# A change to a kernel

A Trainium2 kernel in raw Bass. Each change is traced through the code before it is run; then its result is given, and at the end why.

## The inputs

From the reference program:

~~~python
D_MODEL = 1024
BATCH = 1
SEQ = 256
DEPTH = 2
N_MIXERS = 2
N_A = (DEPTH + 1) // 2
N_B = DEPTH // 2
EPS = 1e-6
M_HEADS = 8
M_DV = D_MODEL // M_HEADS
M_DK = M_DV // 2
M_CHUNK = 128
GATE_CAP = 15.0
A_IN = 2 * M_HEADS * M_DK + 2 * D_MODEL + 2 * M_HEADS
G_CHUNK = 128
G_FFN = 4 * D_MODEL
G_HALF = G_FFN // 2
G_GROUP = 128
G_GROUPS = G_HALF // G_GROUP
FFN_HIDDEN = 4 * D_MODEL
DEPTH_2 = 1
CHUNK = 64
Q_BLOCK = 128
ATT_HEADS = 8
ATT_HEAD_DIM = 64
ATT_WIDTH = ATT_HEADS * ATT_HEAD_DIM
IDX_HEADS = 8
IDX_DIM = 64
TOPK_MAX = 256
REL_BUCKETS = 32
REL_MAX_DIST = 1024
CONV_CH = 512
CONV_WIDTH = 31
N_BRANCH = 2
PEER_HEADS = 8
N_KEYS = 128
N_EXPERTS = N_KEYS * N_KEYS
PEER_QDIM = 256
PEER_HALF = PEER_QDIM // 2
PEER_TOPK = 16
PEER_TOKEN_BLOCK = 128
PLE_DIM = 256
IN_WIDTHS = (ATT_WIDTH, ATT_WIDTH, ATT_WIDTH, IDX_HEADS * IDX_DIM, IDX_DIM, IDX_HEADS, 2 * CONV_CH, N_BRANCH * D_MODEL)
_drawn_inputs = setup_inputs
def setup_inputs(seed=0):
    out = dict(first_inputs(seed))
    for name, value in second_inputs(seed + 1).items():
        if name != "x":
            out[name + "_2"] = value
    return out
def setup_inputs(seed=0):
    import zlib
    import numpy as np
    out = dict(_drawn_inputs(seed))
    spreads = {}
    factors = {'b_b_in': 3.69,
     'b_ln_b': 4.771,
     'rel_bias_2': 3.916,
     'b_gate_2': 7.805,
     'q_norm_g_2': 6.201,
     'k_norm_g_2': 6.072,
     'conv_b_2': 3.092,
     'conv_ln_b_2': 4.4,
     'ple_norm_g_2': 7.224}
    for name, (base, spread) in spreads.items():
        noise = np.random.default_rng([zlib.crc32(name.encode()), seed]).standard_normal(out[name].shape)
        drawn = base * np.exp(spread * noise) if base else spread * noise
        out[name] = __import__('jax').numpy.asarray(drawn.astype(out[name].dtype))
    for name, factor in factors.items():
        out[name] = (out[name] * factor).astype(out[name].dtype)
    return out
~~~

## The kernel

This version passes the check below. Parts that the changes do not touch are left out, as marked.

~~~python
from contextlib import ExitStack
import concourse.bass as bass
from concourse import mybir
ALU = mybir.AluOpType
ACT = mybir.ActivationFunctionType
F32 = mybir.dt.float32
F32R = mybir.dt.float32r
U32 = mybir.dt.uint32
AX_X = mybir.AxisListType.X
P = 128
TOK = 256
TT = TOK // P
D = 1024
DC = D // P
H = 8
DK, DV = 64, 128
# ... lines 17 to 32 left out
RING = 4
HALF = 2048
GBUF = 16
HEADS = 2
SLICE = HEADS * PK
# ... lines 38 to 45 stand in the diff
         "out")
WIDE = ("a_v", "a_o", "a_out", "b_v", "qkv", "out")
LONG = {"down0": 4, "down1": 4, "b_out": 2}
FEWER = {"down0": 2, "down1": 2, "b_out": 2, "att": 2, "conv": 2}
BLOCKS = [(name, FEWER.get(name, n)) for name, n in UNITS]
ADA = {"ada0a": (0, 0), "ada0b": (0, 4), "ada0c": (0, 6), "ada0d": (0, 8), "ada0e": (0, 10), "ada1a": (1, 0),
       "ada1b": (1, 2), "ada1c": (1, 4), "ada1d": (1, 8), "ada1e": (1, 10), "ada1f": (1, 6)}
# ... lines 53 to 63 left out
    out["end"] = at
    return out
# ... lines 66 to 72 stand in the diff
        if name in AHEAD:
            later, count = AHEAD[name]
# ... lines 75 to 78 left out
ORDER = ring_order()
RAW = {slot: h for h, slot in enumerate(ORDER)}
PAIRED = [RAW[name, 2 * i] for name, n in UNITS if name in COLUMNS for i in range(n)]
FIRST = ("a_qk", "up0", "b_u", "up1", "qi")
RAW_OF = [RAW[name, i] for name, n in UNITS if name in SPLIT for i in range(2 * n)]
X_SPLIT = ["norm0", "norm1", "norm2", "norm3", "norm4"]
X_MIXED = ["mix_a", "mix_c"]
POSTS = ["a_out", "down0", "b_out", "down1"]
def signal(name, i):
    units = {"down0": 4, "down1": 4, "b_out": 2, "att": 0.5, "conv": 0.5}.get(name, 1)
    halves = int(2 * units * (i + 1))
    if name in SPLIT:
        return "split_used", SPLIT0[name] + halves
    h = RAW[name, halves - 1]
    return f"raw_free{h % RING}", h // RING + 1
# ... lines 94 to 108 left out
        nb, s = divmod(j, 2 * parts)
# ... lines 110 to 121 left out
def build(nc, A, out):
    with ExitStack() as ctx:
# ... lines 124 to 128 left out
        def sb(name, shape, dt=F32):
            return ctx.enter_context(nc.sbuf_tensor(name, shape, dt))
        ring = sb("ring", [P, RING, HALF])
        modf = sb("mod", [P, 10 * D])
        xs = sb("xs", [P, TT, D])
        with ExitStack() as whole:
            arena = whole.enter_context(nc.sbuf_tensor("arena", [P, 12808], F32))
            ybuf = whole.enter_context(nc.sbuf_tensor("ybuf", [P, TT, D], F32))
            hT = whole.enter_context(nc.sbuf_tensor("hT", [P, DC, TOK], F32))
# ... lines 138 to 145 left out
        cB = sb("cB", [P, DC, P])
        with ExitStack() as dense:
            whi, wlo = [dense.enter_context(nc.sbuf_tensor(name, [P, 2, HALF], F32R)) for name in ("whi", "wlo")]
# ... lines 149 to 206 left out
        vtok = carve(arena, 2048, (TT, H, DV))
# ... lines 208 to 291 left out
        G = ctx.enter_context(nc.psum_tensor("G", [P, 2, 2, 512], F32))
# ... lines 293 to 296 left out
        raw_full = [sem(f"raw_full{i}") for i in range(RING)]
        raw_free = [sem(f"raw_free{i}") for i in range(RING)]
        hi_done, split_used = sem("hi_done"), sem("split_used")
        g_free = [sem("g_free0"), sem("g_free1")]
# ... lines 301 to 304 left out
        def block_done(eng, name, i):
            what, count = signal(name, i)
            eng.wait_ge(sem(what), count)
            return BLOCK0[name] + i
        def read_out(eng, name, i):
            b = BLOCK0[name] + i
            eng.wait_ge(g_free[b % 2], b // 2 + 1)
# ... lines 312 to 314 left out
        def Gc(b):
            return G[:, b, :, :].rearrange("p a (c n) -> p (a c) n", n=TOK)
# ... lines 317 to 319 left out
        def _(sp):
            sp.dma_start(ccol, A["c"]).then_inc(sem("l_c"), 16)
            for h, (name, j) in enumerate(ORDER):
                if h - RING in PAIRED:
                    sp.wait_ge(raw_free[(h + 1) % RING], (h - 3) // RING + 1)
                    sp.sem_inc(raw_free[h % RING], 1)
                if name in COLUMNS and RAW[name, j - j % 2] % RING == RING - 1:
                    j = j + 1 - 2 * (j % 2)
                if h >= RING:
                    sp.wait_ge(raw_free[h % RING], h // RING)
                dst = ring[:, h % RING, :]
                if name in LONG or name in WIDE:
                    dst = dst.rearrange("p (h n) -> p h n", h=2)
                sp.dma_start(dst, slot_source(A["wpack"], name, j)).then_inc(raw_full[h % RING], 16)
# ... lines 334 to 341 left out
        @block.gpsimd
# ... lines 343 to 353 stand in the diff
                    r = 2 * DC * (2 * l + k)
# ... lines 355 to 362 left out
            read_out(pool, "ada0a", 1)
# ... lines 364 to 376 left out
            pool.wait_ge(sem("rel_out"), 16)
# ... lines 378 to 388 stand in the diff
            for k in range(2):
# ... lines 390 to 401 stand in the diff
            pool.wait_ge(sem("dots_done"), 3)
# ... lines 403 to 425 left out
        def _(act):
# ... lines 427 to 431 left out
            made = [0]
            def split_high(q, raw):
                act.wait_ge(raw_full[raw % RING], 16 * (raw // RING + 1))
                if q >= 2:
                    act.wait_ge(split_used, q - 1)
                nc.scalar.activation(whi[:, q % 2, :], ring[:, raw % RING, :], ACT.Copy).then_inc(hi_done, 1)
            def split_one(name, unit, half):
                q = made[0]
                assert q == SPLIT0[name] + 2 * unit + half
                split_high(q, RAW_OF[q])
                made[0] += 1
            def split(name, unit):
                for half in range(2):
                    split_one(name, unit, half)
            def x_high(name):
                for g in range(4):
                    n = TURN0[name] + g
                    act.wait_ge(t_free[n % 2], n // 2 + 1)
                    nc.scalar.activation(hTh[:, 2 * g:2 * g + 2, :], hT[:, 2 * g:2 * g + 2, :],
                                         ACT.Copy).then_inc(sem("x_high"), 1)
            def mixed_high(name):
                for g in range(4):
                    n = TURN0[name] + g
                    act.wait_ge(t_ready, n + 1)
                    nc.scalar.activation(hTh[:, 2 * g:2 * g + 2, :].rearrange("p c n -> p (c n)"), T[:, n % 2, :],
                                         ACT.Copy).then_inc(sem("mixed_high"), 1)
            def norm(n):
# ... lines 459 to 464 left out
                else:
                    for t in range(TT):
                        act.wait_ge(sem(("x_begun", "x_ready")[t]), n)
# ... lines 468 to 474 stand in the diff
                for t in range(TT):
# ... lines 476 to 480 left out
                for t in range(TT):
                    nc.scalar.activation(ybuf[:, t, :], xs[:, t, :], ACT.Copy,
                                         scale=rstd[:, t:t + 1]).then_inc(sem("norm_xhat"), 1)
                split_one(FIRST[n], 0, 0)
                x_high(f"norm{n}")
                split_one(FIRST[n], 0, 1)
            def post(name):
                p, parts = POSTS.index(name), LONG.get(name, 0)
                def y_square(nb, t, b):
                    if p + nb:
                        act.wait_ge(sem("y_square"), 4 * p + 2 * nb + t - 1)
                    nc.scalar.activation(junk[:, 512 * t:512 * t + 512], G[:, b % 2, t, :], ACT.Square,
                                         accum_out=ssy[:, nb, t:t + 1]).then_inc(sem("y_square"), 1)
# ... lines 494 to 499 stand in the diff
                            act.wait_ge(sem("y_row"), 3 * p + 2)
# ... lines 501 to 506 left out
            def ffn(f):
                for u in range(8):
                    split(*((f"up{f}", u + 1) if u < 7 else (f"down{f}", 0)))
                    b = block_done(act, f"up{f}", u)
                    if u >= 2:
                        act.wait_ge(sem("f_low"), 8 * f + u - 1)
                    nc.scalar.activation(fsq[:, u % 2, :, :], Gc(b % 2), ACT.Relu).then_inc(g_free[b % 2], 1)
                    act.wait_ge(sem("f_square"), 8 * f + u + 1)
                    nc.scalar.activation(fhT[:, 4 * u:4 * u + 4, :], fsq[:, u % 2, :, :],
                                         ACT.Copy).then_inc(sem("f_high"), 1)
# ... lines 517 to 519 left out
            norm(0)
            split("a_qk", 1)
# ... lines 522 to 526 left out
            for n, (dst, scale) in enumerate(((qT, 1.0), (kT, DK ** -0.5))):
                if n == 1:
                    split("a_v", 0)
# ... lines 530 to 549 stand in the diff
            for nb in range(2):
                b = block_done(act, "a_o", nb)
                nc.scalar.activation(osig[:, :, nb * 512:(nb + 1) * 512], G[:, b % 2, :, :],
                                     ACT.Sigmoid).then_inc(g_free[b % 2], 1)
# ... lines 554 to 556 left out
            split_one("a_out", 0, 0)
            mixed_high("mix_a")
            split_one("a_out", 0, 1)
            split("a_out", 1)
            post("a_out")
            norm(1)
            ffn(0)
            norm(2)
            act.wait_ge(sem("l_small"), 80)
            for u in range(4):
                split("b_u" if u < 3 else "b_v", (u + 1) % 4)
                b = block_done(act, "b_u", u)
                for c in range(4):
                    ins = nc.scalar.activation(uT[:, 4 * u + c, :], Gc(b % 2)[:, c, :], ACT.Gelu,
                                               bias=bucol[:, 4 * u + c:4 * u + c + 1])
                ins.then_inc(g_free[b % 2], 1)
# ... lines 573 to 585 stand in the diff
                    act.wait_ge(sem("gated"), 2 * r + t + 1)
                    nc.scalar.activation(uhT[part], uT[part], ACT.Copy).then_inc(sem("u_high"), 1)
            post("b_out")
            norm(3)
            ffn(1)
            norm(4)
            split("glu", 0)
            b = block_done(act, "qi", 0)
            nc.scalar.activation(qiT, Gc(b % 2), ACT.Copy).then_inc(g_free[b % 2], 1)
# ... lines 595 to 604 left out
            split("glu", 1)
            b = block_done(act, "glu", 0)
            nc.scalar.activation(aT, Gc(b % 2), ACT.Copy).then_inc(g_free[b % 2], 1)
            rectify(0)
            split("qkv", 0)
            b = block_done(act, "glu", 1)
            nc.scalar.activation(gsig, Gc(b % 2), ACT.Sigmoid).then_inc(g_free[b % 2], 1)
            rectify(1)
            for n, dst in enumerate((qtok, ktok, vatt)):
                if n < 2:
                    split("qkv", n + 1)
# ... lines 616 to 621 left out
                b = block_done(act, "qkv", n)
                nc.scalar.activation(dst, G[:, b % 2, :, :], ACT.Copy).then_inc(g_free[b % 2], 1)
                if n == 0:
                    rectify(2)
            def gate_sigmoid(nb):
                b = block_done(act, "gates", nb)
                nc.scalar.activation(gates[:, :, nb * 512:(nb + 1) * 512], G[:, b % 2, :, :],
                                     ACT.Sigmoid).then_inc(g_free[b % 2], 1)
# ... lines 630 to 651 left out
            def first_head():
                act.wait_ge(sem("head_made"), 1)
                nc.scalar.activation(pqT[:, 0:2, 0:P], M8[:, 4:6, :], ACT.Copy).then_inc(sem("head_query"), 1)
# ... lines 655 to 658 left out
            def queries(e):
                if e < 2:
                    act.wait_ge(sem("query_made"), e + 1)
                else:
                    h = 2 * UNIT0["peer_q"] + (1, 3, 4, 5, 6, 7)[e - 2]
                    act.wait_ge(raw_free[h % RING], h // RING + 1)
# ... lines 665 to 670 left out
                nc.scalar.activation(dst, src.rearrange("p (c n) -> p c n", n=P if e < 4 else TOK),
                                     ACT.Copy).then_inc(sem("query_read"), 1)
# ... lines 673 to 737 left out
        def _(pe):
            def raw(h):
                pe.wait_ge(raw_full[h % RING], 16 * (h // RING + 1))
                return ring[:, h % RING, :].rearrange("p (k n) -> p k n", k=DC)
            def block_free(b):
                if b >= 2:
                    pe.wait_ge(g_free[b % 2], b // 2)
# ... lines 745 to 748 left out
            def wide(b, q, k0, lhs_hi, lhs_lo, first, last):
                wh, wl = [buf[:, q % 2, :].rearrange("p (h k n) -> p h k n", h=2, k=4) for buf in (whi, wlo)]
                for t in range(TT):
                    dst = G[:, b % 2, t, :].rearrange("p (h n) -> p h n", h=2)
# ... lines 753 to 757 left out
            def rows(b, half, w, xT, first=True, last=True):
                for c in range(2):
                    ins = product(G[:, b % 2, half, c * TOK:(c + 1) * TOK], lambda k: w[:, k, c * P:(c + 1) * P],
                                  lambda k: xT[:, k, :], first, last)
# ... lines 762 to 769 stand in the diff
                        raw(h + half)
                    s = h % RING
                    w = (ring[:, s:s + 2, :] if s < RING - 1 else ring[:, 0:RING:RING - 1, :]).rearrange("p s (k c n) -> p s k c n", k=DC, c=2)
                    for k in range(DC):
                        for j in range(4):
                            r = slice(32 * j, 32 * j + 32)
                            dst = G[r, b % 2, 0, 0:P].rearrange("p (s c n) -> p s c n", s=2, c=2)
                            ins = nc.tensor.matmul(dst, cB[:, k, 0:32], w[:, :, k, :, r], start=(k == 0), stop=(k == DC - 1))
                    ins.then_inc(raw_free[(h + 1) % RING], 1)
            def split_half(b, half, q, ready=None):
                wh, wl = [buf[:, q % 2, :].rearrange("p (k n) -> p k n", k=DC) for buf in (whi, wlo)]
                for piece in range(2):
                    dst = G[:, b % 2, half, piece * TOK:(piece + 1) * TOK]
# ... lines 783 to 797 left out
            def simple(kind, xT, name, n=None, u0=0, ready=None):
                for i in range(u0, u0 + (n or dict(UNITS)[name])):
                    b = BLOCK0[name] + i
                    block_free(b)
                    for half in range(2):
                        h = RAW[name, 2 * i + half]
                        if name in SPLIT:
                            pe.wait_ge(raw_free[h % RING], h // RING + 1)
                            q = SPLIT0[name] + 2 * i + half
                            if kind is rows:
                                split_half(b, half, q, ready if half + i == 0 else None)
                            else:
                                if ready and i == 0:
                                    ready(2 * half)
                                    ready(2 * half + 1)
                                wide(b, q, 4 * half, lambda t, k: hTh[:, k, t * P:(t + 1) * P],
                                     lambda t, k: hTl[:, k, t * P:(t + 1) * P], half == 0, half == 1)
                        else:
                            kind(b, half, raw(h), xT).then_inc(raw_free[h % RING], 1)
# ... lines 817 to 820 left out
            def long_sum(name, nb, lhs_hi, lhs_lo, ready):
                b, slots = BLOCK0[name] + nb, 2 * LONG[name]
                block_free(b)
                for s in range(slots):
                    h, q = RAW[name, nb * slots + s], SPLIT0[name] + nb * slots + s
                    pe.wait_ge(raw_free[h % RING], h // RING + 1)
# ... lines 827 to 848 left out
            def norm(n):
# ... lines 850 to 854 left out
                for g in range(4):
                    turn(f"norm{n}", g, [scaled(t, c) for c in (2 * g, 2 * g + 1) for t in range(TT)])
# ... lines 857 to 860 left out
            pe.wait_ge(sem("cB"), 1)
            modulation_columns("ada0a")
# ... lines 863 to 867 left out
            norm(0)
            simple(rows, hT, "a_qk", 1, ready=x_split("norm0"))
            spare("gates")
            pe.wait_ge(sem("l_wgate"), 16)
            for t in range(TT):
                for k in range(DC):
                    ins = nc.tensor.matmul(M[:, 0, 16 * t:16 * t + 16], hT[:, k, t * P:(t + 1) * P], wgate[:, k, :],
                                           start=(k == 0), stop=(k == DC - 1))
            ins.then_inc(m_ready, 1)
            simple(rows, hT, "a_qk", 1, 1)
# ... lines 878 to 883 left out
            simple(wide, hT, "a_v", 1)
            for t in range(TT):
                spare("rb", t)
                pe.wait_ge(sem("diag"), t + 1)
                for g in range(2):
                    ins = nc.tensor.matmul(M[:, g, :], ones[:, :],
# ... lines 890 to 898 stand in the diff
            turn("k_tok", 0, [flipped(kT[:, c, 0:P]) for c in range(4)])
            for t in range(TT):
# ... lines 901 to 905 left out
                ins.then_inc(m_ready, 1)
# ... lines 907 to 913 stand in the diff
            spare("c_loc")
            for c in range(4):
                ins = nc.tensor.matmul(M[:, c // 2, (c % 2) * 256:(c % 2) * 256 + 256], kw[:, c * P:(c + 1) * P],
                                       vtok[:, 0, 2 * c:2 * c + 2, :].rearrange("p h e -> p (h e)"),
# ... lines 918 to 925 left out
            def pv(t):
                spare(f"pv{t}")
                for n in (TURN0["scoreT"] + 2 * t, TURN0["scoreT"] + 2 * t + 1):
                    pe.wait_ge(t_free[n % 2], n // 2 + 1)
# ... lines 930 to 938 stand in the diff
                                       start=True, stop=True)
            ins.then_inc(m_ready, 1)
            turned("n_loc", 1)
# ... lines 942 to 949 stand in the diff
            modulation_columns("ada1b")
            def ffn(f):
                simple(rows, hT, f"up{f}", 2, ready=x_split(f"norm{2 * f + 1}"))
                h0, q0, b0 = RAW[f"up{f}", 2] - 2, SPLIT0[f"up{f}"], BLOCK0[f"up{f}"]
                with pe.Fori(1, 4) as i:
                    for u in range(2):
                        pe.wait_ge(g_free[u], i + (b0 + u) // 2)
                        for half in range(2):
                            h = h0 + 2 * u + half
                            pe.wait_ge(raw_free[h % RING], i + (h // RING + 1))
# ... lines 960 to 963 left out
            norm(1)
            ffn(0)
            simple(modulation, cB, "ada1c", 1)
            norm(2)
            simple(modulation, cB, "ada1c", 1, 1)
            simple(rows, hT, "b_u", ready=x_split("norm2"))
# ... lines 970 to 977 left out
            def mixed_tokens(r):
                spare("sv", r)
                pe.wait_ge(sem("v_normed"), 2 * r + 1)
                for j in range(8):
                    g = 8 * r + j
                    ins = nc.tensor.matmul(M8[:, j, :], vsg[:, 0, g * P:(g + 1) * P], wsT[:, g, :], start=True, stop=True)
                ins.then_inc(m_ready, 1)
                pe.wait_ge(sem("v_normed"), 2 * r + 2)
                for half in range(2):
                    turn("svT", 2 * r + half, [(lambda dst, g=g: nc.tensor.matmul(dst, vsg[:, 1, g * P:(g + 1) * P], wsT[:, g, :],
                                                                                  start=True, stop=True))
                                               for g in range(8 * r + 4 * half, 8 * r + 4 * half + 4)])
            ws_sums(0)
            simple(wide, hT, "b_v", 2)
            ws_sums(1)
            simple(wide, hT, "b_v", 2, 2)
            modulation_columns("ada1d")
            simple(modulation, cB, "ada1e", 1)
            mixed_tokens(0)
            simple(modulation, cB, "ada1e", 1, 1)
            mixed_tokens(1)
            for nb in range(2):
                long_sum("b_out", nb, lambda t, k: uhT[:, k, t * P:(t + 1) * P], lambda t, k: ulT[t][:, k, :],
                         lambda s: pe.wait_ge(sem("u_low"), 2 * (s // 2) + 2))
            modulation_columns("ada1f")
            norm(3)
            ffn(1)
            norm(4)
            simple(rows, hT, "qi", ready=x_split("norm4"))
            spare("kiwi")
            pe.wait_ge(sem("l_kiwi"), 16)
            for k in range(DC):
                nc.tensor.matmul(M[:, 0, 0:TOK], wkiwi[:, k, 0:2 * AH], hT[:, k, :], start=(k == 0), stop=(k == DC - 1))
            for t in range(TT):
                for k in range(DC):
                    ins = nc.tensor.matmul(M[:, 1, H * t:H * t + H], hT[:, k, t * P:(t + 1) * P],
                                           wkiwi[:, k, 2 * AH:], start=(k == 0), stop=(k == DC - 1))
            ins.then_inc(m_ready, 1)
            for i, (t, h0, nh) in enumerate(((0, 0, 8), (1, 0, 4), (1, 4, 4))):
                simple(*((rows, hT, "glu", 1, 0), (rows, hT, "glu", 1, 1), (wide, hT, "qkv", 1, 0))[i])
                if i == 0:
                    pe.wait_ge(m_free, SPARE0["kiwi"] + 1)
                    read_out(pe, "qi", 0)
# ... lines 1021 to 1028 left out
            simple(wide, hT, "qkv", 2, 1)
            pe.wait_ge(sem("l_bgate"), 16)
            def gate_product(nb):
                b = BLOCK0["gates"] + nb
                block_free(b)
                for half in range(2):
                    h, c0 = 2 * (UNIT0["gates"] + nb) + half, 512 * nb + 256 * half
                    w = raw(h)
                    for t in range(TT):
                        dst = G[:, b % 2, t, 256 * half:256 * (half + 1)]
                        nc.tensor.matmul(dst, ones[0:1, :], bgrow[0:1, c0:c0 + 256], start=True, stop=False)
                        ins = product(dst, lambda k: hT[:, k, t * P:(t + 1) * P], lambda k: w[:, k, :], False)
                    ins.then_inc(raw_free[h % RING], 1)
# ... lines 1042 to 1088 left out
            for name, xT in (("att", attT), ("conv", cT)):
# ... lines 1090 to 1094 left out
                for nb in range(2):
# ... lines 1096 to 1103 left out
                    ins.then_inc(raw_free[h % RING], 1)
# ... lines 1105 to 1132 left out
            def release(ins, slot):
                ins.then_inc(raw_free[(2 * UNIT0["peer_q"] + slot) % RING], 1)
# ... lines 1135 to 1222 left out
        def _(dve):
# ... lines 1224 to 1238 left out
            def block_read(ins, name, i):
                ins.then_inc(g_free[(BLOCK0[name] + i) % 2], 1)
# ... lines 1241 to 1244 left out
            made = [0]
            def split_low(q, raw):
                dve.wait_ge(hi_done, q + 1)
                V.tensor_tensor(wlo[:, q % 2, :], ring[:, raw % RING, :], whi[:, q % 2, :].bitcast(F32),
                                ALU.subtract).then_inc(raw_free[raw % RING], 1)
            def split_one(name, unit, half):
                q = made[0]
                assert q == SPLIT0[name] + 2 * unit + half
                split_low(q, RAW_OF[q])
                made[0] += 1
# ... lines 1255 to 1264 stand in the diff
                        V.tensor_tensor(hTl[:, c, :], hT[:, c, :], hTh[:, c, :].bitcast(F32),
                                        ALU.subtract).then_inc(sem("x_low"), 1)
            def turned_in(name):
                for g in range(4):
                    n = TURN0[name] + g
                    dve.wait_ge(sem("mixed_high"), 4 * X_MIXED.index(name) + g + 1)
                    V.tensor_tensor(hTl[:, 2 * g:2 * g + 2, :].rearrange("p c n -> p (c n)"), T[:, n % 2, :],
                                    hTh[:, 2 * g:2 * g + 2, :].rearrange("p c n -> p (c n)").bitcast(F32),
                                    ALU.subtract).then_inc(t_free[n % 2], 1)
            def modulations(name, units=(0, 1)):
                l, first = ADA[name]
                dve.wait_ge(sem(f"l_mod{l}"), 32)
                for i in units:
                    b = block_done(dve, name, i)
                    part = mod_part(l, first // 2)[:, i * 512:(i + 1) * 512]
                    block_read(V.tensor_tensor(part, part, G[:, b % 2, 0, :], ALU.add), name, i)
                for i in units:
                    read_out(dve, name, i)
            def pick_columns(name, i):
                l, first = ADA[name]
                b = block_done(dve, name, i)
                m, half = (first + i) // 2, (first + i) % 2
                block_read(V.tensor_tensor(picked, G[:, b % 2, 0, 0:P].rearrange("p (c n) -> p c n", c=4),
                                           bcast(eye32, 1, 4), ALU.mult), name, i)
                read_out(dve, name, i)
                link(V.tensor_reduce(mcol[:, l, m - m // 3, 4 * half:4 * half + 4], picked, AX_X, ALU.add))
            def bias_columns(name):
                l, first = ADA[name]
                m = first // 2 - first // 6
                part = slice(m, m + dict(UNITS)[name] // 2)
                link(V.tensor_tensor(mcol[:, l, part, :], mcol[:, l, part, :], bcol[:, l, part, :], ALU.add))
            def columns(name):
                for i in range(dict(UNITS)[name]):
                    pick_columns(name, i)
                bias_columns(name)
# ... lines 1300 to 1307 left out
            def norm(n, filler=None):
# ... lines 1309 to 1313 left out
                elif n < 5:
                    for t in range(TT):
# ... lines 1316 to 1323 left out
                        if filler and filler != "ada1c":
                            pick_columns(filler, t)
                        elif filler and t == 1:
# ... lines 1327 to 1333 stand in the diff
                        src = T[:, p, (c % 2) * TOK:(c % 2 + 1) * TOK]
                        if n < 4:
                            ins = V.tensor_scalar(hT[:, c, :], src, scol[:, n, c:c + 1],
                                                  mcol[:, n // 2, 2 * (n % 2), c:c + 1], ALU.mult, ALU.add)
                        else:
# ... lines 1339 to 1347 stand in the diff
                else:
                    for g in range(4):
                        evac(g)
                    reciprocal()
            def y_rows(p, nb):
                name, part = POSTS[p], slice(nb * 512, (nb + 1) * 512)
                b = block_done(dve, name, nb)
                row = mod_part(p // 2, 3 * (p % 2) + 2)[:, part]
                y = ybuf if p == 0 else y2
                for t in (nb, 1 - nb):
                    if (nb, t) != (1, 1):
                        dve.wait_ge(sem("y_square"), 4 * p + 2 * nb + t + 1)
                    ins = V.tensor_tensor(y[:, t, part], G[:, b % 2, t, :], row, ALU.mult)
# ... lines 1361 to 1363 left out
                        ins.then_inc(sem("y_row"), 1)
# ... lines 1365 to 1370 stand in the diff
                y = ybuf if p == 0 else y2
# ... lines 1372 to 1381 left out
            def squares(f):
                for u in range(8):
                    sq, part = fsq[:, u % 2, :, :], slice(4 * u, 4 * u + 4)
                    split(*((f"up{f}", u + 1) if u < 7 else (f"down{f}", 0)))
# ... lines 1386 to 1388 left out
                    V.tensor_tensor(flT[:, part, :], sq, fhT[:, part, :].bitcast(F32), ALU.subtract).then_inc(sem("f_low"), 1)
            def long_lows(name, j0, j1):
                for j in range(j0, j1):
                    split_one(name, j // 2, j % 2)
# ... lines 1393 to 1398 left out
            V.tensor_copy(cB[:, :, :], bcast(cact, 2, P)).then_inc(sem("cB"), 1)
            dve.wait_ge(sem("l_consts"), 16)
            link(V.tensor_reduce(eye32, ident.rearrange("p (g i) -> p i g", g=4), AX_X, ALU.add))
            for i in range(4):
                pick_columns("ada0a", i)
# ... lines 1404 to 1406 left out
            bias_columns("ada0a")
# ... lines 1408 to 1411 left out
            norm(0)
            split("a_qk", 1)
# ... lines 1414 to 1421 left out
            split_one("a_v", 0, 0)
            spare_done("cum")
            spare_read(V.tensor_copy(gcum, M[:, 0, 0:32].rearrange("p (t a n) -> p t a n", t=TT, a=2)), "cum")
            link(V.tensor_tensor(gr, gii, gcum[:, :, 0, :], ALU.subtract))
# ... lines 1426 to 1440 stand in the diff
            link(V.tensor_scalar(nmx, mx, -1.0, None, ALU.mult))
            link(V.tensor_tensor(dif, mprev, mx, ALU.subtract))
# ... lines 1443 to 1453 stand in the diff
            for t in range(TT):
# ... lines 1455 to 1461 left out
            for t in range(TT):
# ... lines 1463 to 1465 left out
                spare_read(V.tensor_tensor(d, MP, d, ALU.mult), "score", t)
# ... lines 1467 to 1473 stand in the diff
            spare_read(V.tensor_copy(cbd[DK:P, :, DV:], m4[DK:P, :, DV:]), "c_loc")
            p = turn_done("n_loc", 0)
            t4 = T[:, p, :].rearrange("p (c n) -> p c n", c=4)
# ... lines 1477 to 1487 stand in the diff
            p = turn_done("qn", 0)
            V.tensor_copy(qnv.rearrange("p (c n) -> p c n", c=4),
                          T[:, p, :].rearrange("p (c n) -> p c n", c=4)[:, :, 0:2]).then_inc(t_free[p], 1)
# ... lines 1491 to 1498 stand in the diff
            link(V.scalar_tensor_tensor(out=dabs, in0=den, scalar=-1.0, in1=den, op0=ALU.mult, op1=ALU.max))
# ... lines 1500 to 1502 left out
            for t in range(TT):
                link(V.tensor_tensor(decT[:, t, :, :], dec[:, t, :, :], dec[:, t, :, :], ALU.mult))
# ... lines 1505 to 1511 stand in the diff
                link(V.tensor_tensor(hfac[:, t, :], hfac[:, t, :], dinv[:, t, :], ALU.mult))
# ... lines 1513 to 1519 stand in the diff
            split("a_out", 1)
# ... lines 1521 to 1525 left out
            norm(1, "ada1b")
            squares(0)
            long_lows("down0", 2, 10)
            y_rows(1, 0)
            long_lows("down0", 10, 16)
            scale_column(1, 0)
            post(1)
            norm(2, "ada1c")
            dve.wait_ge(sem("l_ws"), 16)
            V.tensor_tensor(wsT, wsT, bcast(upper, 1, GG), ALU.mult).then_inc(sem("ws_masked"), 1)
            for u in (1, 2, 3):
                split("b_u", u)
            split("b_v", 0)
# ... lines 1539 to 1549 left out
                for t in range(TT):
                    V.bn_stats(bst[:, t, nb, :], vsg[:, t, nb * 512:(nb + 1) * 512]).then_inc(sem("v_stats"), 1)
# ... lines 1552 to 1557 stand in the diff
                if nb:
                    statistics(nb - 1)
# ... lines 1560 to 1565 left out
            pick_columns("ada1d", 0)
            dve.wait_ge(sem("ln_std"), 1)
            link(V.reciprocal(lnr, lnstd))
            for r in range(2):
                for t in range(TT):
                    v = vsg[:, t, r * D:(r + 1) * D]
                    V.tensor_scalar(v, v, mv[:, t, 0:1], lnr[:, t:t + 1], ALU.subtract, ALU.mult).then_inc(sem("v_normed"), 1)
                if r == 0:
                    pick_columns("ada1d", 1)
                    bias_columns("ada1d")
            modulations("ada1e", (0,))
            for i in range(4):
                read_out(dve, "b_u", i)
            def gate(t, r):
                for j in range(8):
                    g = 8 * r + j
# ... lines 1582 to 1602 left out
            def gated_low(t, r):
                c = slice(8 * r, 8 * r + 8)
# ... lines 1605 to 1618 stand in the diff
            scale_column(1, 1)
            long_lows("b_out", 4, 6)
            y_rows(2, 0)
            long_lows("b_out", 6, 8)
            gain_row(1, 1)
            post(2)
            norm(3, "ada1f")
            squares(1)
            long_lows("down1", 2, 10)
            y_rows(3, 0)
            long_lows("down1", 10, 16)
            post(3)
            norm(4)
            split("glu", 0)
# ... lines 1633 to 1652 left out
            for i, (t, h0, nh) in enumerate(((0, 0, 8), (1, 0, 4), (1, 4, 4))):
                split(*(("glu", 1), ("qkv", 0), ("qkv", 1))[i])
# ... lines 1655 to 1819 left out
            def first_heads():
# ... lines 1821 to 1834 left out
                V.tensor_tensor(topv[:, 0:HEADS, :], topv[:, 0:HEADS, :], bcast(gmax[:, 0:HEADS], 2, PK),
                                ALU.subtract).then_inc(sem("topv"), 1)
            def choose(q, part):
# ... lines 1838 to 1845 left out
                else:
# ... lines 1847 to 1854 left out
                    V.tensor_tensor(topv[:, h, :], topv[:, h, :], bcast(gmax[:, h], 2, PK),
                                    ALU.subtract).then_inc(sem("topv"), 1)
# ... lines 1857 to 1902 left out
            def embed_add(t):
                dve.wait_ge(sem("proj_done"), t + 1)
                for nb in range(2):
                    n = slice(nb * 512, (nb + 1) * 512)
                    dve.wait_ge(sem("ple_sig"), 2 * t + nb + 1)
                    V.tensor_tensor(sig[:, t, n], G[:, 0, nb, :], sig[:, t, n], ALU.mult).then_inc(sem("proj_read"), 1)
# ... lines 1909 to 1999 left out
~~~

## The check

Each version is built for the chip and then run in the instruction-level simulator with its race detector on. The run must end, and the outputs must be finite and agree with the reference within bounds. A version can fail by a data race, a semaphore race, a deadlock, NaN or inf, wrong values, a read of memory that it has not written, or a refusal by the build. The simulator fills memory that was never written with NaN and refuses most reads of bytes that still belong to an earlier tile.

## Change 1, to the kernel above

~~~diff
--- before.py
+++ after.py
@@ -38,8 +38,8 @@
 SLICES = H // HEADS
 STEPS = TT * SLICES
 DIAGS = 8
-UNITS = [("ada0a", 4), ("a_qk", 2), ("a_v", 2), ("ada0c", 2), ("a_o", 2), ("ada0b", 2), ("ada0d", 2),
-         ("ada1a", 2), ("ada0e", 2), ("a_out", 2), ("ada1b", 2), ("up0", 8), ("down0", 8), ("ada1c", 2), ("b_u", 4),
+UNITS = [("ada0a", 4), ("a_qk", 2), ("a_v", 2), ("a_o", 2), ("ada0b", 2), ("ada0c", 2), ("ada0d", 2),
+         ("ada0e", 2), ("ada1a", 2), ("a_out", 2), ("ada1b", 2), ("up0", 8), ("down0", 8), ("ada1c", 2), ("b_u", 4),
          ("b_v", 4), ("ada1d", 2), ("ada1e", 2), ("b_out", 4), ("ada1f", 2), ("up1", 8), ("down1", 8), ("qi", 1),
          ("glu", 2), ("qkv", 3), ("gates", 4), ("att", 1), ("conv", 1), ("out", 2), ("peer_q", 4), ("ple", 2)]
 SPLIT = ("a_qk", "a_v", "a_o", "a_out", "up0", "down0", "b_u", "b_v", "b_out", "up1", "down1", "qi", "qkv", "glu",
@@ -66,7 +66,7 @@
 UNIT0, BLOCK0, TURN0, SPARE0 = starts(UNITS), starts(BLOCKS), starts(TURNS), starts(SPARES)
 SPLIT0 = starts([(name, 2 * n * (name in SPLIT)) for name, n in UNITS])
 COLUMNS = ("ada0a", "ada0c", "ada0d", "ada1a", "ada1b", "ada1d", "ada1f")
-AHEAD = {'ada0c': ('a_o', 2)}
+AHEAD = {'ada1b': ('up0', 1), 'ada1c': ('b_u', 1), 'ada1d': ('b_out', 2), 'ada1f': ('up1', 1)}
 def ring_order():
     order, taken = [], {}
     for name, n in UNITS:
@@ -343,11 +343,6 @@
         def _(pool):
             def load(dst, src, name):
                 pool.dma_start(dst, src).then_inc(sem(name), 16)
-            def low(name):
-                q, raw = SPLIT0[name], RAW[name, 0]
-                pool.wait_ge(hi_done, q + 1)
-                nc.gpsimd.tensor_tensor(wlo[:, q % 2, :], ring[:, raw % RING, :], whi[:, q % 2, :].bitcast(F32),
-                                        ALU.subtract).then_inc(raw_free[raw % RING], 1)
             load(consts[:, :], A["consts"], "l_consts")
             for l in range(2):
                 for k in range(2):
@@ -378,11 +373,9 @@
             pool.wait_ge(m_free, SPARE0["pv1"] + 1)
             for k in range(2):
                 load(gain0[:, k, :], A["norm_g"][0, 2 * k + 1].partition_broadcast(P), "l_gain")
-            low("up0")
             pool.wait_ge(sem("x_ready"), 2)
             load(wsT, A["wsT"], "l_ws")
             load(bsrow.rearrange("p a b -> p (a b)"), A["bs"].partition_broadcast(P), "l_sgu")
-            low("b_u")
             for n in (TURN0["norm2"] + 2, TURN0["norm2"] + 3):
                 pool.wait_ge(t_free[n % 2], n // 2 + 1)
             load(bvrow, A["bv"].partition_broadcast(P), "l_bv")
@@ -390,12 +383,10 @@
                 if k == 1:
                     pool.wait_ge(sem("gains"), 3)
                 load(gain1, A["norm_g"][1, 2 * k + 1].partition_broadcast(P), "l_gain")
-            low("up1")
             pool.wait_ge(sem("x_ready"), 4)
             load(wkiwi, A["wkiwi"], "l_kiwi")
             load(relH, bass.AP(rel_dram.tensor, 0, [[1, P], [RELS, H], [1, TOK]]), "l_relh")
             load(clng, A["conv_ln_g"].partition_broadcast(P), "l_cln")
-            low("qi")
             for n in (TURN0["norm4"] + 2, TURN0["norm4"] + 3):
                 pool.wait_ge(t_free[n % 2], n // 2 + 1)
             load(bgrow[0:1, :], A["b_gate"].unsqueeze(0), "l_bgate")
@@ -468,7 +459,6 @@
                         link(nc.scalar.activation(ybuf[:, t, :], xs[:, t, :], ACT.Square, accum_out=ss[:, t:t + 1]))
                         nc.scalar.activation(std[:, t:t + 1], ss[:, t:t + 1], ACT.Sqrt, bias=epsc,
                                              scale=1.0 / D).then_inc(sem(("norm_std0", "norm_std")[t]), 1)
-                    split_one(FIRST[n], 0, 0)
                     x_high(f"norm{n}")
                     split_one(FIRST[n], 0, 1)
                     return
@@ -494,6 +484,8 @@
                 for nb in range(2):
                     for j in range(2 * parts * nb + 2, min(2 * parts * (nb + 1) + 2, 4 * parts)):
                         split_one(name, j // 2, j % 2)
+                    if nb == 1:
+                        split_one(FIRST[p + 1], 0, 0)
                     b = block_done(act, name, nb)
                     for t in range(TT):
                         if (nb, t) == (1, 1):
@@ -530,20 +522,15 @@
                 b = block_done(act, "a_qk", n)
                 nc.scalar.activation(dst, Gc(b % 2), ACT.Copy, scale=scale).then_inc(g_free[b % 2], 1)
             split("a_v", 1)
-            for nb in range(2):
-                if nb == 1:
-                    split_one("a_o", 0, 0)
-                b = block_done(act, "a_v", nb)
-                nc.scalar.activation(vtok[:, :, 4 * nb:4 * nb + 4, :].rearrange("p t h e -> p t (h e)"),
-                                     G[:, b % 2, :, :], ACT.Copy).then_inc(g_free[b % 2], 1)
-            split_one("a_o", 0, 1)
             act.wait_ge(sem("mx"), 1)
             link(nc.scalar.activation(einter, dif, ACT.Exp))
             link(nc.scalar.activation(enm, mj, ACT.Exp, scale=-1.0))
             nc.scalar.activation(wgt, wdif, ACT.Exp, scale=-1.0).then_inc(sem("wgt"), 1)
             for nb in range(2):
-                if nb == 1:
-                    split("a_o", 1)
+                b = block_done(act, "a_v", nb)
+                nc.scalar.activation(vtok[:, :, 4 * nb:4 * nb + 4, :].rearrange("p t h e -> p t (h e)"),
+                                     G[:, b % 2, :, :], ACT.Copy).then_inc(g_free[b % 2], 1)
+                split("a_o", nb)
                 for h in range(H):
                     nc.scalar.activation(dec[:, nb, h, :], dec[:, nb, h, :], ACT.Exp,
                                          bias=nmx[:, nb, h:h + 1]).then_inc(sem("decay"), 1)
@@ -573,13 +560,14 @@
             for nb in range(4):
                 if nb < 3:
                     split("b_v", nb + 1)
+                else:
+                    split_one("b_out", 0, 0)
                 read_out(act, "b_v", nb)
                 v = vsg[:, :, nb * 512:(nb + 1) * 512]
                 nc.scalar.activation(v, v, ACT.Gelu).then_inc(sem("v_gelu"), 1)
             act.wait_ge(sem("ln_var"), 1)
             nc.scalar.activation(lnstd, mv[:, :, 1], ACT.Sqrt, bias=epsc).then_inc(sem("ln_std"), 1)
-            for n in range(2):
-                split_one("b_out", 0, n)
+            split_one("b_out", 0, 1)
             for r in range(2):
                 for t in range(TT):
                     part = (slice(None), slice(8 * r, 8 * r + 8), slice(t * P, (t + 1) * P))
@@ -762,8 +750,8 @@
                 return ins
             def modulation(b, half, w, xT):
                 return product(G[:, b % 2, 0, half * 256:(half + 1) * 256], lambda k: xT[:, k, :], lambda k: w[:, k, :])
-            def modulation_columns(name, units=(0, 1, 2, 3)):
-                for i in units[0:dict(UNITS)[name]]:
+            def modulation_columns(name):
+                for i in range(dict(UNITS)[name]):
                     b, h = BLOCK0[name] + i, RAW[name, 2 * i]
                     block_free(b)
                     for half in range(2):
@@ -890,9 +878,7 @@
                                            diag[:, t, 4 * g:4 * g + 4, :].rearrange("p h n -> p (h n)"),
                                            start=True, stop=True)
                 ins.then_inc(m_ready, 1)
-                if t == 0:
-                    simple(wide, hT, "a_v", 1, 1)
-            modulation_columns("ada0c")
+            simple(wide, hT, "a_v", 1, 1)
             simple(wide, hT, "a_o")
             for i in range(2):
                 read_out(pe, "a_qk", i)
@@ -907,7 +893,8 @@
                 if t == 0:
                     simple(modulation, cB, "ada0b")
                 else:
-                    modulation_columns("ada0d", (0,))
+                    modulation_columns("ada0c")
+                    modulation_columns("ada0d")
             for i in range(2):
                 read_out(pe, "a_v", i)
             turned("k_tok", 1)
@@ -930,9 +917,8 @@
                 for h in range(H):
                     ins = nc.tensor.matmul(M8[:, h, :], decT[:, t, h, :], vtok[:, t, h, :], start=True, stop=True)
                 ins.then_inc(m_ready, 1)
-            modulation_columns("ada0d", (1,))
+            simple(modulation, cB, "ada0e")
             pv(0)
-            modulation_columns("ada1a", (0,))
             spare("qc")
             for c in range(4):
                 ins = nc.tensor.matmul(M[:, c // 2, (c % 2) * 256:(c % 2) * 256 + 256], qT[:, c, P:2 * P], cbd[:, c, :],
@@ -942,8 +928,7 @@
             turn("qn", 0, [(lambda dst, c=c: nc.tensor.matmul(dst[:, 0:2], qT[:, c, P:2 * P], nbd[:, c, :],
                                                               start=True, stop=True)) for c in range(4)])
             pv(1)
-            modulation_columns("ada1a", (1,))
-            simple(modulation, cB, "ada0e")
+            modulation_columns("ada1a")
             pe.wait_ge(sem("mixed_a"), 2)
             turn_stream("mix_a", ybuf)
             simple(wide, hT, "a_out", ready=mixed_split("mix_a"))
@@ -1255,10 +1240,12 @@
             def split(name, unit):
                 for half in range(2):
                     split_one(name, unit, half)
-            def x_parts(name, evac):
+            def x_parts(name, evac, n):
                 for g in range(5):
                     if g < 4:
                         evac(g)
+                    if (n, g) == (0, 2):
+                        split_one(FIRST[n], 0, 0)
                     if g > 0:
                         c = slice(2 * g - 2, 2 * g)
                         dve.wait_ge(sem("x_high"), 4 * X_SPLIT.index(name) + g)
@@ -1327,7 +1314,6 @@
                             modulations(filler, (0,))
                     if filler and filler != "ada1c":
                         bias_columns(filler)
-                    made[0] += 1
                 def evac(g):
                     p = turn_done(f"norm{n}", g)
                     for c in (2 * g, 2 * g + 1):
@@ -1339,9 +1325,7 @@
                             ins = V.tensor_scalar(hT[:, c, :], src, ncols[:, n, c:c + 1], None, ALU.mult)
                     ins.then_inc(t_free[p], 1)
                 if n < 5:
-                    x_parts(f"norm{n}", evac)
-                    if n == 0:
-                        split_one(FIRST[n], 0, 0)
+                    x_parts(f"norm{n}", evac, n)
                     split_one(FIRST[n], 0, 1)
                     if filler == "ada1c":
                         modulations(filler, (1,))
@@ -1365,6 +1349,7 @@
                 if nb == 0:
                     V.tensor_scalar(ybias, ssy[:, 0, :], 1.0 / D, EPS, ALU.mult, ALU.add).then_inc(sem("y_bias"), 1)
             def post(p):
+                split_one(FIRST[p + 1], 0, 0)
                 y_rows(p, 1)
                 dve.wait_ge(sem("y_row"), 3 * p + 3)
                 read_out(dve, POSTS[p], 0)
@@ -1426,15 +1411,14 @@
             for t in range(TT):
                 V.tensor_tensor(diag[:, t, :, :], bcast(ident, 1, H), bcast(gr[:, t, :], 2, P), ALU.mult).then_inc(sem("diag"), 1)
             split_one("a_v", 0, 1)
-            split_one("a_v", 1, 0)
             for t in range(TT):
                 spare_done("rb", t)
                 link(V.tensor_reduce(maxr[:, t, :], M8, AX_X, ALU.max))
                 spare_read(V.tensor_tensor(dec[:, t, :, :], M8, bcast(causal, 1, H), ALU.add), "rb", t)
                 if t == 0:
-                    split_one("a_v", 1, 1)
-                    split_one("a_o", 0, 0)
+                    split_one("a_v", 1, 0)
                 link(V.tensor_reduce(rowm[:, t, :], dec[:, t, :, :], AX_X, ALU.max))
+            split_one("a_v", 1, 1)
             link(V.scalar_tensor_tensor(out=mprev[:, 1, :], in0=maxr[:, 0, :], scalar=0.0, in1=gcum[:, 0, 1, :],
                                         op0=ALU.max, op1=ALU.add))
             link(V.tensor_tensor(mx, mprev, rowm, ALU.max))
@@ -1443,11 +1427,8 @@
             link(V.tensor_tensor(mj, gcum[:, :, 0, :], mx, ALU.add))
             V.scalar_tensor_tensor(out=wdif, in0=maxr[:, 0, :], scalar=0.0, in1=gr[:, 0, :],
                                    op0=ALU.max, op1=ALU.subtract).then_inc(sem("mx"), 1)
-            pick_columns("ada0c", 0)
-            split_one("a_o", 0, 1)
-            pick_columns("ada0c", 1)
-            bias_columns("ada0c")
-            split("a_o", 1)
+            for i in range(2):
+                split("a_o", i)
             for i in range(2):
                 read_out(dve, "a_o", i)
             dve.wait_ge(sem("l_hnorm"), 16)
@@ -1467,7 +1448,9 @@
                 link(V.tensor_reduce(rsum[:, t, :], dec[:, t, :, :], AX_X, ALU.add))
                 if t == 0:
                     modulations("ada0b")
-            pick_columns("ada0d", 0)
+                else:
+                    columns("ada0c")
+                    columns("ada0d")
             spare_done("c_loc")
             m4 = M[:, :, :].rearrange("p b (c n) -> p (b c) n", n=2 * DV)
             link(V.tensor_copy(cbd[0:DK, :, 0:DV], m4[0:DK, :, 0:DV]))
@@ -1477,11 +1460,9 @@
             link(V.tensor_copy(nbd[0:DK, :, 0:1], t4[0:DK, :, 0:1]))
             V.tensor_copy(nbd[DK:P, :, 1:2], t4[DK:P, :, 0:1]).then_inc(t_free[p], 1)
             copies("scoreT", [decT[:, t, 4 * g:4 * g + 4, :].rearrange("p h n -> p (h n)") for t in range(TT) for g in range(2)])
-            pick_columns("ada0d", 1)
-            bias_columns("ada0d")
+            modulations("ada0e")
             spare_done("pv0")
             spare_read(V.tensor_copy(dec[:, 0, :, :], M8), "pv0")
-            pick_columns("ada1a", 0)
             dve.wait_ge(sem("rel_out"), 16)
             spare_done("qc")
             spare_read(V.tensor_tensor(qc, M8, bcast(einter[:, 1, :], 2, DV), ALU.mult), "qc")
@@ -1491,8 +1472,6 @@
             dve.wait_ge(t_free[p], (TURN0["qn"] // 2) + 1)
             spare_done("pv1")
             spare_read(V.tensor_tensor(dec[:, 1, :, :], M8, qc, ALU.add), "pv1")
-            pick_columns("ada1a", 1)
-            bias_columns("ada1a")
             link(V.tensor_copy(den[:, 0, :], rsum[:, 0, :]))
             link(V.tensor_tensor(den[:, 1, :], qnv, einter[:, 1, :], ALU.mult))
             link(V.tensor_tensor(den[:, 1, :], den[:, 1, :], rsum[:, 1, :], ALU.add))
@@ -1505,7 +1484,6 @@
                 link(V.tensor_reduce(ssn[:, t, :], decT[:, t, :, :], AX_X, ALU.add))
                 V.scalar_tensor_tensor(out=ssd[:, t, :], in0=ssn[:, t, :], scalar=1.0 / DV, in1=dabs[:, t, :],
                                        op0=ALU.mult, op1=ALU.mult).then_inc(sem("ssd"), 1)
-            modulations("ada0e", (0,))
             for t in range(TT):
                 dve.wait_ge(sem("hroot"), t + 1)
                 link(V.reciprocal(hfac[:, t, :], hroot[:, t, :]))
@@ -1513,7 +1491,7 @@
                 link(V.tensor_tensor(dec[:, t, :, :], dec[:, t, :, :], bcast(hfac[:, t, :], 2, DV), ALU.mult))
                 V.tensor_tensor(ybuf[:, t, :], dec[:, t, :, :].rearrange("p h n -> p (h n)"), osig[:, t, :],
                                 ALU.mult).then_inc(sem("mixed_a"), 1)
-            modulations("ada0e", (1,))
+            columns("ada1a")
             split_one("a_out", 0, 0)
             turned_in("mix_a")
             split_one("a_out", 0, 1)
@@ -1552,6 +1530,8 @@
             for nb in range(4):
                 if nb < 3:
                     split("b_v", nb + 1)
+                else:
+                    split_one("b_out", 0, 0)
                 b = block_done(dve, "b_v", nb)
                 block_read(V.tensor_tensor(vsg[:, :, nb * 512:(nb + 1) * 512], G[:, b % 2, :, :],
                                            bcast(bvrow[:, nb * 512:(nb + 1) * 512], 1, TT), ALU.add), "b_v", nb)
@@ -1605,14 +1585,13 @@
                 part = (slice(None), c, slice(t * P, (t + 1) * P))
                 dve.wait_ge(sem("u_high"), 2 * r + t + 1)
                 V.tensor_tensor(ulT[t][:, c, :], uT[part], uhT[part].bitcast(F32), ALU.subtract).then_inc(sem("u_low"), 1)
-            split_one("b_out", 0, 0)
+            split_one("b_out", 0, 1)
             for r in range(2):
                 for t in range(TT):
                     gate(t, r)
                 for t in range(TT):
                     gated_low(t, r)
                 if r == 0:
-                    split_one("b_out", 0, 1)
                     modulations("ada1e", (1,))
             gain_row(1, 0)
             long_lows("b_out", 2, 4)
~~~

### Trace

1. The diff, in order.
- `UNITS`: ada0c moves behind ada0b, ada0e moves ahead of ada1a. This changes ring slots, block numbers and PSUM banks of G.
- `AHEAD`: the ada0c/a_o entry goes; entries appear for ada1b (up0, 1), ada1c (b_u, 1), ada1d (b_out, 2), ada1f (up1, 1). This changes ring order.
- GpSimd: `low` and its four calls go (wlo, `raw_free`, `hi_done`).
- ScalarE: the first half of `FIRST[n]` for n>=1 moves from `norm` to `post`; the a_v copies move behind `mx`; b_out halves are split at `nb == 3` and after `ln_std`.
- TensorE: `modulation_columns` loses `units`; a_v, ada0c, ada0d, ada0e and ada1a are reordered.
- VectorE: `x_parts` gets `n`; `made[0] += 1` goes; `post` splits `FIRST[p + 1]`; column reads move; b_out half 0 is split at `nb == 3` and half 1 before the gate loop.

2. Split order against `assert q == SPLIT0[name] + 2 * unit + half`. ScalarE: a_qk 0-3, a_v 0-3, a_o 0-3, a_out 0-3, up0 0 (in `post`), up0 1 (`norm(1)`), the rest of up0, down0, b_u 0 (`post`), b_u 1 to 7, b_v 0 to 7, b_out 0 at `nb == 3`, b_out 1 after the Sqrt, b_out 2 to 7, up1 0, and so on to qi. VectorE gives the same sequence: a_qk 0 at `(n, g) == (0, 2)`, then each `FIRST[p + 1]` half 0 in `post(p)`. The removed `made[0] += 1` stood for the GpSimd split, so removing both agrees. The asserts hold.

3. Block order. TensorE issues ada0a, a_qk, a_v, a_o, ada0b, ada0c, ada0d, ada0e, ada1a, a_out, ada1b, which is the new `UNITS` order. All block counts are even, so `g_free[u]` in the `Fori` of `ffn` still has an even `b0`. This closes.

4. Attention part. Does ScalarE waiting for `mx` before it copies a_v lock anything? `mx` needs both rb products and VectorE's a_v splits. ScalarE has issued all a_v splits by `split("a_v", 1)`, whose `split_used` waits need only a_v unit 0, which TensorE runs before rb. TensorE's a_v unit 1 needs a_qk block 1, released earlier. a_o unit 0 needs the a_v block 0 copy, which follows `mx`. VectorE's `split("a_o", i)` comes after `mx`. No cycle. vtok's readers on TensorE stand behind `read_out(pe, "a_v", i)`.

5. ada0c to ada1a. TensorE issues ada0c and ada0d at t=1; VectorE reads them with `columns` at its t=1 after the score read. ada0e precedes pv(0) on both sides. ada1a follows pv(1), and `columns("ada1a")` comes before the a_out splits. Each block's bank is released by the VectorE read of the block two before it. No cycle.

6. Ring positions. The bodies at lines 75 to 78 are left out. How are the count and place of `AHEAD` to be read? The old entry `('a_o', 2)` gives a constraint. The old VectorE order was a_o half 0, `pick_columns("ada0c", 0)`, a_o half 1, `pick_columns("ada0c", 1)`. Two halves placed directly ahead of ada0c fit that exactly: ada0c's last slot reuses a_o half 1's slot. Four halves ahead would block the first pick. Placing a_o wholly behind ada0c would make the entry idle. The reading "count ring slots ahead of the name" is taken.
Slots then: ada0a 0-7, a_qk 8-11, a_v 12-15, a_o 16-19, ada0b 20-23, ada0c 24-27, ada0d 28-31, ada0e 32-35, ada1a 36-39, a_out 40-43, up0 half 0 at 44, ada1b 45-48, up0 49-63, down0 64-79, b_u half 0 at 80, ada1c 81-84, b_u 85-91, b_v 92-99, b_out halves 0 and 1 at 100 and 101, ada1d 102-105, ada1e 106-109.

7. A pair at odd slots: ada1b has pairs 45,46 and 47,48. The second has s=3; SP swaps `j`, so slot 0 carries j=2 and slot 3 carries j=3, and `ring[:, 0:RING:RING-1, :]` reads slot 0 then slot 3. SP at h=51 finds 47 in `PAIRED` and waits `raw_free[0]` >= 13, which slot 48's matmul gives. Correct.

8. up0 half 0 at 44: slot 48 needs it freed. VectorE frees it at the head of `post(0)`, before `norm(1, "ada1b")` reads the columns. ScalarE's high part waits only for a_out unit 1 half 0. It closes. b_u at 80 and ada1c's slot 84: freed in `post(1)`, before `norm(2, "ada1c")`. It closes. up1 and ada1f repeat the first pattern with `post(2)`. It closes.

9. b_out at 100 and 101, ada1d at 102-105. Slot 104 reuses 100, freed by VectorE at `nb == 3`. Slot 105 reuses 101: SP runs `sp.wait_ge(raw_free[h % RING], h // RING)`, that is `raw_free[1]` >= 26, and the 26th increment is the `split_low` of b_out half 1.
Where is that split on VectorE? The sequence after the b_v loop is: `pick_columns("ada1d", 0)`; `ln_std`; the `v_normed` loop with `pick_columns("ada1d", 1)` at r=0; `modulations("ada1e", (0,))`; the b_u read-outs; then `split_one("b_out", 0, 1)`.
`pick_columns("ada1d", 1)` calls `block_done`, which waits for slot 105's release, `raw_free[1]` >= 27. TensorE gives it only after `raw(h + half)` has seen slot 105 loaded, `raw_full[1]` >= 432. SP loads 105 only after `raw_free[1]` >= 26. VectorE gives that only after the pick has passed. The cycle is closed: VectorE, TensorE, SP, VectorE.

10. Could something else free slot 101? `low` is gone from GpSimd and never covered b_out. Could the hidden lines 1560-1565 split half 1? Then the printed `split_one("b_out", 0, 1)` would fail its assert, so no. Could `sp.sem_inc` give the increment? It fires only for `h - RING in PAIRED`, and 101 is not paired. The absolute numbers do not matter: half 1 stands four slots before ada1d's last slot. SP is one in-order stream, so it never gets past slot 105.

11. Does the old code avoid this? There ada1d and ada1e both preceded all of b_out in the ring, so neither read needed a b_out half freed. The new entry puts two halves ahead while VectorE splits only one before the reads.

12. Weighing. The block order, the split counters and the odd pairs close. The b_out half 1 / ada1d unit 1 cycle holds on every schedule, since every edge is a semaphore wait on an in-order stream. No earlier fault was found in the printed lines. The one inference is the reading of `AHEAD`, which the old a_o interleaving supports. Forecast: the run stops with VectorE, TensorE and SP waiting on one another in the second gated block.

Verdict before the run: it deadlocks (chance of passing: 6 in 100).

### Result

The version deadlocked.

~~~text
DeadlockException: Deadlock detected!
simulate(): machine quiescent with 49 timeline(s) still parked — deadlock:
  core 0 I-10813: parked on SemWait { wait: SyncWait { sync_type: semaphore, id: 105, ant_name: Some("raw_free1"), wait_mode: sem_ge_imm, wait_value: Some(27), wait_reg: None }, receive_overhead_ns: 7 }
  core 0 I-285: parked on SemWait { wait: SyncWait { sync_type: semaphore, id: 105, ant_name: Some("raw_free1"), wait_mode: sem_ge_imm, wait_value: Some(26), wait_reg: None }, receive_overhead_ns: 0 }
  core 0 I-2977: parked on SemWait { wait: SyncWait { sync_type: semaphore, id: 194, ant_name: Some("gated"), wait_mode: sem_ge_imm, wait_value: Some(1), wait_reg: None }, receive_overhead_ns: 8 }
[cut]
~~~

## Trying a fix

Step 9 found this fault. `raw_free1` at 26 fits SP waiting before it loads slot 105, and 27 fits VectorE in `pick_columns("ada1d", 1)`; `gated` at 1 is ScalarE, waiting downstream. The message is cut. Half 1 must be split on VectorE before that pick.

~~~diff
--- before.py
+++ after.py
@@ -1552,4 +1552,5 @@
                     V.tensor_scalar(v, v, mv[:, t, 0:1], lnr[:, t:t + 1], ALU.subtract, ALU.mult).then_inc(sem("v_normed"), 1)
                 if r == 0:
+                    split_one("b_out", 0, 1)
                     pick_columns("ada1d", 1)
                     bias_columns("ada1d")
@@ -1586,5 +1587,4 @@
                 dve.wait_ge(sem("u_high"), 2 * r + t + 1)
                 V.tensor_tensor(ulT[t][:, c, :], uT[part], uhT[part].bitcast(F32), ALU.subtract).then_inc(sem("u_low"), 1)
-            split_one("b_out", 0, 1)
             for r in range(2):
                 for t in range(TT):
~~~

VectorE then frees slot 101 before it waits for slot 105. ScalarE makes the high half right after `ln_std`, needing only the last b_v halves consumed, so no new cycle appears. The split order and count stay the same. The up1 half ahead of ada1f is freed at the head of `post(2)`, before `norm(3, "ada1f")`. The remaining risk is a race or a wait in the later parts that the first run never reached. Chance of passing: 85 in 100.

The patched version passed the check.

The pass confirms that splitting b_out half 1 before the second ada1d pick removes the cycle. The version was not run on a chip. The patch cures the fault and keeps `AHEAD` whole. Besides the second ada1d pick and its `bias_columns`, the r=1 `v_normed` pass, `modulations("ada1e", (0,))` and the b_u read-outs no longer stand ahead of the split on VectorE. The `AHEAD` count is another place. "Needing only" is loose: `split_high` also waits for `raw_full`. The slot numbers rest on step 6's reading of left-out lines.

## Why change 1 failed

The deciding rule comes from the code: a load into a reused slot waits for the release of the slot's last content. Before the change ada1d lay directly behind b_v in the ring, so its four slots reused those of the last four b_v halves, which VectorE releases before its ada1d picks. A chip would hang too: the Trainium skill's page on debugging hangs lists unsatisfiable semaphore waits as a cause.

The trace in hindsight. Step 9 decided it, and its two `raw_free[1]` waits are the message's.

Step 1 is false on one point: the new `UNITS` order does not change the PSUM banks of G. Each reordered name has 2 blocks, so every block number keeps its parity, and `b % 2` picks the same bank as before.

Step 3 is false: "All block counts are even". qi has 1 block and qkv has 3. Its conclusion stands, because both come after up1, so the blocks ahead of each `ffn` still sum to an even number.

Step 8 is false in one word: ScalarE's high part of up0 half 0 does not wait "only" for a_out unit 1 half 0, since `split_high` also waits for `raw_full`. Its conclusion stands.

Step 6 rested on left-out lines and inferred the meaning of the `AHEAD` count. The result agrees with it, since the message's `raw_free1` values fit slots 101 and 105, and so does the pass of the patched version, which moved only half 1's split on VectorE. Step 6 excludes a count of whole units, because the old kernel's `('a_o', 2)` would then have blocked its first pick.

To carry over. When loads are moved ahead in a slot ring, find for each later load the slot it reuses, and check that the consumer freeing that slot does not stand, on its own in-order engine, behind a wait on that later load's result.
